# A change to a kernel

A Trainium2 kernel in Tile for eight cores. Each change is traced through the code before it is run; then its result is given, and at the end why.

## The inputs

From the reference program:

~~~python
D_MODEL = 1024
BATCH = 1
SEQ = 512
DEPTH = 2
GRID_W = 64
CTX_LEN = 256
ROPE_THETA = 10000.0
EPS = 1e-6
Q_BLOCK = 128
MLA_HEADS = 4
MLA_Q_RANK = 256
MLA_KV_RANK = 128
MLA_NOPE = 64
MLA_ROPE = 32
MLA_V = 64
DIFF_HEADS = 4
DIFF_QK = 32
DIFF_V = 2 * DIFF_QK
GQA_HEADS = 8
GQA_KV_HEADS = 2
GQA_DIM = 64
GQA_GROUP = GQA_HEADS // GQA_KV_HEADS
MIX_WIDTH = MLA_HEADS * MLA_V + DIFF_HEADS * DIFF_V + GQA_HEADS * GQA_DIM
FFN_HIDDEN = -(-8 * D_MODEL // (3 * 256)) * 256
IN_SIZES = (
    MLA_Q_RANK,
    MLA_KV_RANK + MLA_ROPE,
    DIFF_HEADS * 2 * DIFF_QK,
    DIFF_HEADS * 2 * DIFF_QK,
    DIFF_HEADS * DIFF_V,
    GQA_HEADS * GQA_DIM,
    GQA_KV_HEADS * GQA_DIM,
    GQA_KV_HEADS * GQA_DIM,
)
IN_WIDTH = sum(IN_SIZES)
MLA_SCALE = 1.0 / math.sqrt(MLA_NOPE + MLA_ROPE)
DIFF_SCALE = 1.0 / math.sqrt(DIFF_QK)
GQA_SCALE = 1.0 / math.sqrt(GQA_DIM)
kernel_name = "hymba_style_mla_diff_gqa_dit_block"
_drawn_inputs = setup_float32
def setup_float32(seed: int = 0) -> dict:
    key = jax.random.key(0)
    ks = iter(jax.random.split(key, 32))
    def nrm(shape, scale):
        return jax.random.normal(next(ks), shape, jnp.float32) * scale
    def gain(shape):
        return 1.0 + 0.05 * jax.random.normal(next(ks), shape, jnp.float32)
    D = D_MODEL
    return {
        "x": nrm((BATCH, SEQ, D), 1.0),
        "c": nrm((BATCH, D), 1.0),
        "ctx": nrm((BATCH, CTX_LEN, D), 1.0),
        "c_ctx": nrm((D,), 1.0),
        "w_ada": nrm((DEPTH, D, 6 * D), 0.5 * D ** -0.5),
        "b_ada": nrm((DEPTH, 6 * D), 0.01),
        "g_attn_pre": gain((DEPTH, D)),
        "g_attn_post": gain((DEPTH, D)),
        "w_in": nrm((DEPTH, D, IN_WIDTH), D ** -0.5),
        "g_mla_q": gain((DEPTH, MLA_Q_RANK)),
        "w_mla_qb": nrm((DEPTH, MLA_Q_RANK, MLA_HEADS * (MLA_NOPE + MLA_ROPE)), MLA_Q_RANK ** -0.5),
        "g_mla_kv": gain((DEPTH, MLA_KV_RANK)),
        "w_mla_kvb": nrm((DEPTH, MLA_KV_RANK, MLA_HEADS * (MLA_NOPE + MLA_V)), MLA_KV_RANK ** -0.5),
        "lambda_q1": nrm((DEPTH, DIFF_QK), 0.1),
        "lambda_k1": nrm((DEPTH, DIFF_QK), 0.1),
        "lambda_q2": nrm((DEPTH, DIFF_QK), 0.1),
        "lambda_k2": nrm((DEPTH, DIFF_QK), 0.1),
        "g_diff_sub": gain((DEPTH, DIFF_V)),
        "g_gqa_q": gain((DEPTH, GQA_DIM)),
        "g_gqa_k": gain((DEPTH, GQA_DIM)),
        "w_out": nrm((DEPTH, MIX_WIDTH, D), MIX_WIDTH ** -0.5),
        "g_ffn_pre": gain((DEPTH, D)),
        "g_ffn_post": gain((DEPTH, D)),
        "w_ffn_gate": nrm((DEPTH, D, FFN_HIDDEN), D ** -0.5),
        "w_ffn_up": nrm((DEPTH, D, FFN_HIDDEN), D ** -0.5),
        "w_ffn_down": nrm((DEPTH, FFN_HIDDEN, D), FFN_HIDDEN ** -0.5),
    }
def setup_float32(seed=0):
    import zlib
    import numpy as np
    out = dict(_drawn_inputs(seed))
    spreads = {}
    factors = {'g_attn_pre': 3.248,
     'g_attn_post': 2.794,
     'g_mla_q': 8.0,
     'g_mla_kv': 7.177,
     'lambda_q1': 7.352,
     'lambda_k1': 8.0,
     'lambda_q2': 7.781,
     'lambda_k2': 6.442,
     'g_diff_sub': 3.172,
     'g_gqa_q': 8.0,
     'g_gqa_k': 8.0,
     'g_ffn_post': 2.901}
    for name, (base, spread) in spreads.items():
        noise = np.random.default_rng([zlib.crc32(name.encode()), seed]).standard_normal(out[name].shape)
        drawn = base * np.exp(spread * noise) if base else spread * noise
        out[name] = __import__('jax').numpy.asarray(drawn.astype(out[name].dtype))
    for name, factor in factors.items():
        out[name] = (out[name] * factor).astype(out[name].dtype)
    return out
def setup_inputs():
    return {k: jnp.asarray(v).astype(jnp.bfloat16) for k, v in setup_float32(0).items()}
~~~

## The kernel

This version passes the check below. Parts that the changes do not touch are left out, as marked.

~~~python
import math
import numpy as np
import concourse.bass as bass
from concourse import mybir
BF = mybir.dt.bfloat16
H16 = mybir.dt.float16
F32 = mybir.dt.float32
ACT = mybir.ActivationFunctionType
ALU = mybir.AluOpType
AX = mybir.AxisListType
RG = [list(range(8))]
D = 1024
T = 96
NL = 64
EPS = 1e-6
MLA_SCALE = 1.0 / math.sqrt(96)
# ... lines 17 to 47 left out
def kernel(tc, ins, outs):
    nc = tc.nc
    V, S, G, PE = nc.vector, nc.scalar, nc.gpsimd, nc.tensor
# ... lines 51 to 55 left out
    with ExitStack() as es:
        P1 = es.enter_context(tc.sbuf_pool(name="persist", bufs=1))
        PW = es.enter_context(tc.sbuf_pool(name="weights", bufs=1))
        WK = es.enter_context(tc.sbuf_pool(name="work", bufs=1))
        PS = es.enter_context(tc.psum_pool(name="ps", bufs=2))
        def big(dt=F32):
            n = 512 if dt == F32 else 1024
            return PS.tile([128, 2, n], dt, name="big", tag="big", bufs=2)
        def st(dt=F32):
            return PS.tile([128, 512 if dt == F32 else 1024], dt, name="st", tag="st", bufs=4)
        def touch(dst, src):
            G.tensor_copy(dst, src)
        def exchange(pairs, n_sems=None, **kw):
            with tc.collective(
                replica_groups=RG, shared_outs=[o for o, _, _ in pairs], sems=len(pairs)
            ) as cc:
                incs = []
                for (o, i, pat), sem in zip(pairs, cc.sems):
                    incs.append(cc.remote_dma_broadcast_einops(o, i, remote_sem=sem, **pat))
                for (o, i, pat), sem, inc in zip(pairs, cc.sems, incs):
                    cc.wait_inc(sem, inc, acquire=[o])
        AG = dict(repeat="R p f -> S p R f")
        AGV = dict(repeat="R b t f -> S (R t) b f")
        A2A = dict(rearrange="R p S f -> S p R f")
        c2 = P1.tile([128, 2], BF, name="c2")
        nc.scalar.dma_start(out=c2[:, 0:1], in_=ins["c"][0].unsqueeze(1))
        nc.scalar.dma_start(out=c2[:, 1:2], in_=ins["c_ctx"].unsqueeze(1))
        vga = P1.tile([16, 128], BF, name="vga")
        nc.scalar.dma_start(out=vga[:], in_=ins["g_attn_pre"].rearrange("l (b p) -> (l b) p", p=128))
        tc.keep_in_program_order(S.preload_act_table_set("silu_and_others"))
# ... lines 86 to 96 left out
        identh = P1.tile([128, 128], H16, name="identh")
        nc.sync.dma_start(out=identh[:], in_=eye[:, :])
# ... lines 99 to 115 left out
        W_GROUPS = [
            ("kv1", [(256, 160), (1696, 256)]),
            ("kv2", [(672, 512)]),
            ("dq", [(416, 256)]),
            ("qa", [(0, 256)]),
            ("gq", [(1184, 512)]),
        ]
        def load_w_in(l, names, gate=None, tiles=None, skip=None):
            res = tiles if tiles is not None else {}
            src = ins["w_in"][l].rearrange("(k p) n -> p k n", p=128)
            for nm, parts in W_GROUPS:
# ... lines 127 to 133 left out
                for i, (c0, w) in enumerate(parts):
# ... lines 135 to 137 left out
                    for k in (0, 4) if w >= 512 else (0,):
# ... lines 139 to 141 left out
                        nc.sync.dma_start(out=t[:, k:ke, o : o + w], in_=src[:, k:ke, c0 : c0 + w])
# ... lines 143 to 145 left out
        def load_mla(l):
            wqb = PW.tile([128, 2, 384], BF, name=f"wqb{l}", tag="wqb")
            nc.sync.dma_start(out=wqb[:], in_=ins["w_mla_qb"][l].rearrange("(k p) n -> p k n", p=128))
            wkvb = PW.tile([128, 512], BF, name=f"wkvb{l}", tag="wkvb")
            nc.sync.dma_start(out=wkvb[:], in_=ins["w_mla_kvb"][l])
            return wqb, wkvb
        def load_w_out(l, gate):
# ... lines 153 to 155 left out
            src = ins["w_out"][l].rearrange("(k p) n -> p k n", p=128)
            for h in range(4):
                nc.sync.dma_start(out=t[:, 2 * h : 2 * h + 2], in_=src[:, 2 * h : 2 * h + 2])
            return t
        def load_ffn(l, gate):
# ... lines 161 to 167 left out
            touch(wd[0:1, 0:3, 0:1], gate.to_broadcast([1, 3, 1]) if False else gate.unsqueeze(1).to_broadcast([1, 3, 1]))
# ... lines 169 to 171 left out
        def load_ada(l, c0, c1, gate):
            touch(ada[l][0:1, c0 : c0 + 1], gate)
            nc.sync.dma_start(out=ada[l][:, c0:c1], in_=ins["w_ada"][l, :, c0:c1])
# ... lines 175 to 178 left out
        V.tensor_copy(ident[:], identh[:])
# ... lines 180 to 182 left out
        ktx = P1.tile([128, 8, 3, T], H16, name="KTX")
        V.memset(ktd[64:128], 0.0)
        V.memset(ktx[64:128], 0.0)
        ones = P1.tile([128, 128], BF, name="ones")
        V.memset(ones[:], 1.0)
        blk = P1.tile([128, 128], BF, name="blk")
        V.memset(blk[:], 0.0)
        V.memset(blk[0:64, 0:64], 1.0)
        V.memset(blk[64:128, 64:128], 1.0)
        epst = P1.tile([128, 1], F32, name="epst")
        V.memset(epst[:], EPS)
        vad = P1.tile([128, 6, 256], H16, name="VAD")
        vax = P1.tile([128, 6, 384], H16, name="VAX")
        ckt = P1.tile([128, 8, T], H16, name="CKT")
        ksd = P1.tile([64, 4, T], H16, name="KSD")
        ksx = P1.tile([64, 3, T], H16, name="KSX")
        qt = P1.tile([128, 10, 2 * T], H16, name="QT")
# ... lines 200 to 206 stand in the diff
        lsum = P1.tile([128, 2, 2], F32, name="lsum")
        lexp = P1.tile([128, 2, 2], F32, name="lexp")
        nlam = P1.tile([128, 2], F32, name="nlam")
        comb = P1.tile([128, 2, 96], H16, name="comb")
        gdsl = P1.tile([128, 2], F32, name="gdsl")
        def setup_rope():
            V.tensor_scalar(gq_b[:, :, 0], gq_b[:, :, 0], GQA_SCALE, None, ALU.mult)
            for l in range(2):
                for w in range(2):
                    V.tensor_mul(gtab[:, l, w, 0:64], rope[:, 64:128], gq_b[:, l, w])
                    V.tensor_mul(gtab[:, l, w, 64:96], rope[:, 128:160], gq_b[:, l, w, 32:64])
                    V.tensor_mul(gtab[:, l, w, 96:128], rope[:, 160:192], gq_b[:, l, w, 0:32])
            V.tensor_scalar(ropeq[:], rope[:, 0:64], DIFF_SCALE, None, ALU.mult)
        def setup_lam():
# ... lines 221 to 223 left out
            for l in range(2):
                li = 0.8 - 0.6 * math.exp(-0.3 * l)
                V.tensor_scalar(gdsl[:, l : l + 1], gds[:, l : l + 1], 1.0 - li, None, ALU.mult)
            S.activation(lexp[:], lsum[:], ACT.Exp)
            for l in range(2):
# ... lines 229 to 232 left out
                for w, o in ((64, 0), (32, 64)):
                    for q in range(128 // w):
                        p0 = w * q
                        blkI = identh[p0 : p0 + w, p0 : p0 + w]
                        dst = comb[p0 : p0 + w, l, o : o + w]
                        if q % 2 == 0:
                            G.tensor_copy(dst, blkI)
                        else:
                            V.tensor_scalar(dst, blkI, nl[p0 : p0 + w], None, ALU.mult)
        sc2 = P1.tile([128, 2], H16, name="sc2")
        S.activation(sc2[:], c2[:], ACT.Silu)
        tc.keep_in_program_order(S.preload_act_table_set("natural_log_exp_and_others"))
# ... lines 245 to 253 left out
        def ada_out(ps, nb, nm):
# ... lines 255 to 258 left out
            exchange([(ma[:], mp[:], AG)])
            return ma
        def ada_send(b0, nb, nm):
            ps = st()
            ada_mm(ps, b0, b0 + nb, b0)
            return ada_out(ps, nb, nm)
        def ada_recv(ma, b0, nb):
            mflat = mods[:, b0 : b0 + nb].rearrange("p b c -> p (b c)")
            V.tensor_reduce(out=mflat, in_=ma[:].rearrange("p r f -> p f r"), axis=AX.X, op=ALU.add)
            V.tensor_add(
                mods[:, b0 : b0 + nb], mods[:, b0 : b0 + nb],
                bT[:, b0 : b0 + nb].unsqueeze(2).to_broadcast([128, nb, 2]),
# ... lines 271 to 274 left out
        def spread(dst, src, nq):
            G.tensor_copy(dst[:, :, 0:NL], src[:, :, 0:1].to_broadcast([128, 8, NL]))
            if nq > NL:
                G.tensor_copy(dst[:, :, NL:T], src[:, :, 1:2].to_broadcast([128, 8, T - NL]))
        def prep_A(l, which):
# ... lines 280 to 284 left out
            V.tensor_mul(t[:], t[:], g.unsqueeze(2).to_broadcast([128, 8, 2]))
            ax = P1.tile([128, 8, T], H16, name="Ax", tag="Ax", bufs=1)
            bx = P1.tile([128, 8, T], H16, name="Bx", tag="Bx", bufs=1)
# ... lines 288 to 291 left out
        def prep_G(l, which):
# ... lines 293 to 296 left out
            V.tensor_mul(t[:], mod(l, part), g.unsqueeze(2).to_broadcast([128, 8, 2]))
# ... lines 298 to 300 left out
        def rstd_from(ps_ap, n, shape, nm, dt=F32):
            lnv = WK.tile(shape, F32, name=f"ln_{nm}", tag="s2k", bufs=6)
            S.activation(lnv[:], ps_ap, ACT.Ln, bias=epst[0 : shape[0]], scale=1.0 / n)
            r = WK.tile(shape, dt, name=f"rs_{nm}", tag="s2k", bufs=6)
            S.activation(r[:], lnv[:], ACT.Exp, scale=-0.5)
            return r
        def warm(ps, n):
            for _ in range(n):
                PE.matmul(ps[:, 0:512], lhsT=identh[:], rhs=wz[:], start=True, stop=True)
            return ps
        def sumsq_T(src, nq, nm):
            sq = WK.tile([128, 8, T], BF, name="sqT", tag="sqT", bufs=2)
            for h in range(2):
                S.activation(sq[:, 4 * h : 4 * h + 4, 0:nq], src[:, 4 * h : 4 * h + 4], ACT.Square)
            ps = warm(st(), 5)
# ... lines 316 to 327 left out
        load_w_in(0, ["kv2"], None, w_in[0])
        ma0 = ada_send(0, 16, "a0")
        g0 = sent["mp"][0:1, 0:1]
        load_w_in(0, ["kv1", "dq"], g0, w_in[0])
        load_vg()
        mla_w[0] = load_mla(0)
        load_w_in(0, ["qa"], g0, w_in[0])
        load_small()
        G.memset(qt[:], 0.0)
# ... lines 337 to 341 left out
        V.tensor_copy(xT[:], xv)
        rs0 = sumsq_T(xT[:], T, "attn")
        vps = big(BF)
        PE.transpose(vps[:, 0, 0:96], vb[:], ident[0:96, 0:96])
        PE.transpose(vps[:, 0, 96:112], vga[:], ident[0:16, 0:16])
        vecA = P1.tile([128, 112], F32, name="vecA")
        V.tensor_copy(vecA[:], vps[:, 0, 0:112])
        vecB = P1.tile([128, 54], F32, name="vecB")
        bT = vecA[:, 0:96]
        def gvec(i, l):
            return vecA[:, 96 + 8 * l : 104 + 8 * l] if i == 0 else vecB[:, 16 * i - 16 + 8 * l : 16 * i - 8 + 8 * l]
        def load_vecB():
# ... lines 354 to 368 stand in the diff
        def mla_trans(l, parts):
            wqb, wkvb, wv = parts
            wkT = P1.tile([64, 4, 128], H16, name=f"wkT{l}", tag="wkT")
            wqT = P1.tile([64, 4, 256], H16, name=f"wqT{l}", tag="wqT")
            tp, tq = st(H16), st(H16)
            for h in range(4):
                PE.transpose(tp[0:64, 128 * h : 128 * h + 128], wkvb[:, 128 * h : 128 * h + 64], identh[:])
            for h in range(4):
                for k in range(2):
                    PE.transpose(
                        tq[0:64, 256 * h + 128 * k : 256 * h + 128 * k + 128],
                        wqb[:, k, 96 * h : 96 * h + 64], identh[:],
                    )
            V.tensor_copy(wkT[:], tp[0:64, 0:512].rearrange("p (h c) -> p h c", h=4))
            S.copy(wqT[:], tq[0:64, 0:1024].rearrange("p (h c) -> p h c", h=4))
            return wqT, wkT
        def mla_prod(l, parts):
            wqT, wkT = parts
            cps = [st(), st()]
            for k in range(2):
                for h in range(4):
                    PE.matmul(
                        cps[k][:, 128 * h : 128 * h + 128], lhsT=wqT[:, h, 128 * k : 128 * k + 128],
                        rhs=wkT[:, h], start=True, stop=True,
                    )
            wc = P1.tile([128, 2, 512], H16, name=f"wc{l}", tag="wc")
            S.copy(wc[:, 0], cps[0][:])
            S.copy(wc[:, 1], cps[1][:])
            return wc
        wc = {}
        t0 = WK.tile([128, 8, T], F32, name="nm_t", tag="t32")
        for k0, k1, e in ((0, 5, V), (5, 8, G)):
            e.tensor_mul(t0[:, k0:k1], xT[:, k0:k1], rs0[:].unsqueeze(1).to_broadcast([128, k1 - k0, T]))
# ... lines 402 to 404 left out
        V.tensor_mul(a0s[:], a0s[:], gvec(0, 0).unsqueeze(2).to_broadcast([128, 8, 2]))
        h0 = WK.tile([128, 8, T], H16, name="hT", tag="hT")
        b0s = mod(0, 0)
        for k in (6, 7):
            for sg_, (c0, c1) in enumerate(((0, NL), (NL, T))):
                S.activation(
                    h0[:, k, c0:c1], t0[:, k, c0:c1], ACT.Identity, scale=a0s[:, k, sg_ : sg_ + 1],
                    bias=b0s[:, k, sg_ : sg_ + 1],
                )
        for k0, k1, e in ((0, 2, V), (4, 6, G), (2, 4, V)):
            for sg_, (c0, c1) in enumerate(((0, NL), (NL, T))):
                w = (128, k1 - k0, c1 - c0)
                e.tensor_mul(t0[:, k0:k1, c0:c1], t0[:, k0:k1, c0:c1], a0s[:, k0:k1, sg_ : sg_ + 1].to_broadcast(w))
            for sg_, (c0, c1) in enumerate(((0, NL), (NL, T))):
                w = (128, k1 - k0, c1 - c0)
                e.tensor_add(h0[:, k0:k1, c0:c1], t0[:, k0:k1, c0:c1], b0s[:, k0:k1, sg_ : sg_ + 1].to_broadcast(w))
        mla_parts = {}
        def add_norm(ys, l, which, nq, nxt, hook=None):
# ... lines 423 to 425 left out
            sq = WK.tile([128, 8, nq], BF, name="sqT", tag="sqT", bufs=2)
            hs = (slice(0, 4), slice(4, 8))
            for k0, k1, v in ys:
                S.activation(sq[:, k0:k1], v, ACT.Square)
            ps = warm(st(), 1)
# ... lines 431 to 435 left out
            def rb(r, n):
                return r[:].unsqueeze(1).to_broadcast([128, n, nq])
            def add(e, k0, k1, dst=None):
                e.tensor_add(
                    xT[:, k0:k1, 0:nq] if dst is None else dst, xT[:, k0:k1, 0:nq], u[:, k0:k1]
                )
            if nxt is None:
                xb = [WK.tile([128, 4, nq], BF, name="xb", tag="s2k", bufs=6) for _ in range(2)]
# ... lines 444 to 449 left out
            hT = WK.tile([128, 8, nq], H16, name="hT", tag="hT")
            sq = WK.tile([128, 8, nq], BF, name="sqT", tag="sqT", bufs=2)
            for h in range(2):
                V.tensor_mul(u[:, hs[h]], u[:, hs[h]], rb(rs, 4))
            add(G, 6, 8)
            add(V, 0, 4)
            add(V, 4, 6)
            for k0, k1 in ((0, 4), (4, 6), (6, 8)):
                S.activation(sq[:, k0:k1], xT[:, k0:k1, 0:nq], ACT.Square)
            for k0, k1 in ((0, 4), (4, 6), (6, 8)):
                V.tensor_mul(t[:, k0:k1], xT[:, k0:k1, 0:nq], ax[:, k0:k1, 0:nq])
            ps = warm(st(), 5)
            for k in range(8):
                PE.matmul(ps[:, 0:nq], lhsT=ones[:], rhs=sq[:, k], start=k == 0, stop=k == 7)
            rs = rstd_from(ps[:, 0:nq], D, [128, nq], "T", H16)
            if hook:
                hook()
            for h in range(2):
# ... lines 468 to 478 stand in the diff
            e.tensor_add(dst, t1[0:np_], t2[0:np_])
        def proj(t, hT, np_, w=0):
            ps = warm(st(), w)
            n = t.shape[2]
            for k in range(8):
                PE.matmul(ps[0:np_, 0:n], lhsT=hT[:, k, 0:np_], rhs=t[:, k], start=k == 0, stop=k == 7)
            return ps[0:np_]
        def stats(dst, src, scale):
            sq = WK.tile([T, 512], F32, name="sqq", tag="s2k", bufs=6)
            n = src.shape[1]
            S.activation(sq[0 : src.shape[0], 0:n], src, ACT.Square, scale=scale, accum_out=dst)
        def rstd_tok(m, nm):
            p, n = m.shape
            a_ = WK.tile([T, 16], F32, name="rt_l", tag=f"rl_{nm}")
            b_ = WK.tile([T, 16], F32, name="rt_r", tag=f"rr_{nm}")
            S.activation(a_[0:p, 0:n], m, ACT.Ln, bias=epst[0:p])
            S.activation(b_[0:p, 0:n], a_[0:p, 0:n], ACT.Exp, scale=-0.5)
            return b_
        for l in range(2):
            nq = T if l == 0 else NL
            W = w_in[l]
            vsd = WK.tile([T, 256], H16, name="vsd", tag="vsd")
            vsx = WK.tile([T, 384], H16, name="vsx", tag="vsx")
# ... lines 502 to 518 stand in the diff
            V.tensor_copy(ksd[:], tpb[0:64, 0 : 4 * T].rearrange("p (s t) -> p s t", s=4))
            exchange(
                [
                    (ktd[0:64].rearrange("p r s t -> p r (s t)"), ksd[:].rearrange("p s t -> p (s t)"), AG),
                    (vad[:], vsd[:].rearrange_multi_partition("(b t) f -> b t f", b=6), AGV),
                ]
# ... lines 525 to 546 stand in the diff
                for h in range(2):
                    V.tensor_copy(
                        qt[32 * h : 32 * h + 32, 2:6, o + w * h : o + w * h + w], ta[32 * h : 32 * h + 32, 0:4, a0 : a0 + w]
                    )
            rope_apply(kr[:, 0:32].unsqueeze(1), a[:, 128:160].unsqueeze(1), CCs, SSs, 1, T, V)
            rope_apply(
                heads(kr[:, 320:448], 2), gkn[:], gtab[:, l, 1, 0:64], gtab[:, l, 1, 64:128], 2, T, V
            )
            tpa = big(H16)[:, 0]
            PE.transpose(tpa[:, 0:T], ckn[:], identh[0:T, 0:T])
            for i, c0 in enumerate((0, 320, 384)):
                PE.transpose(tpa[0:64, T * (i + 1) : T * (i + 2)], kr[:, c0 : c0 + 64], identh[0:T, 0:T])
            cs = WK.tile([128, T], H16, name="cs", tag="cs")
# ... lines 560 to 590 stand in the diff
                mq, mq2 = st(), st()
                for k in range(2):
                    PE.matmul(
                        mq2[0:nq, 0:128], lhsT=qaT[:, k, 0:nq], rhs=heads(wqb[:, k], 4)[:, :, 64:96],
                        start=k == 0, stop=k == 1,
                    )
                for h in range(4):
                    for k in range(2):
                        PE.matmul(
                            mq[:, nq * h : nq * h + nq], lhsT=wc[l][:, k, 128 * h : 128 * h + 128],
                            rhs=qaT[:, k, 0:nq], start=k == 0, stop=k == 1,
                        )
                mqv = mq[:, 0 : 4 * nq].rearrange("p (h u t) -> p u h t", u=2, h=2)
                rope_apply(heads(qr[0:nq, 0:128], 4), heads(mq2[0:nq, 0:128], 4), CCs[0:nq], SSs[0:nq], 4, nq, V)
                accs["mqv"] = mqv
            def mla_ql():
                mqv = accs.pop("mqv")
                for o, a0, w in segs:
                    S.copy(ql[:, :, o : o + 2 * w].rearrange("p u (h t) -> p u h t", h=2), mqv[:, :, :, a0 : a0 + w])
            def mla_cols():
                tm = st(H16)[0:32].rearrange("p (s t) -> p s t", t=128)
                for h in range(4):
                    PE.transpose(tm[:, h, 0:nq], qr[0:nq, 32 * h : 32 * h + 32], identh[0:nq, 0:nq])
                for o, a0, w in segs:
                    V.tensor_copy(
                        qt[0:32, 0:2, o : o + 2 * w].rearrange("p u (h t) -> p u h t", h=2),
# ... lines 617 to 647 stand in the diff
                w_out[0] = load_w_out(0, g1)
            def next_loads_b():
                g2 = sent["mp"][0:1, 0:1]
                ffn_w[0] = load_ffn(0, g2)
                w_in[1] = load_w_in(1, ["kv1", "kv2"], g2)
                mla_w[1] = load_mla(1)
            def next_loads_c(g3):
                ada[1] = WK.tile([128, 6144], BF, name="ada1", tag="rv")
                for h in range(3):
                    load_ada(1, 2048 * h, 2048 * h + 2048, g3)
                load_w_in(1, ["dq", "qa", "gq"], g3, w_in[1])
                w_out[1] = load_w_out(1, g3)
# ... lines 660 to 665 left out
            CC = {0: 2, 1: 7, 2: 8, 3: 11, 4: 14}
            GRP = {"m": (0, 3), "d": (3, 9), "g0": (9, 12), "g1": (12, 15)}
            grp_of = lambda u: "m" if u < 2 else ("d" if u < 6 else ("g0" if u < 8 else "g1"))
            accs, P, PT = {}, {}, {}
            has_ctx = lambda u: l == 0 and u in (1, 3, 5, 7, 8)
            def kslot(u):
                return ktx[:, :, 0] if u < 2 else (ktd[:, :, u - 2] if u < 6 else ktx[:, :, 1 + (u - 6) // 2])
            def by_block(ap):
                return ap.rearrange("p r (b t) -> p b r t", t=16)
            def scores(u):
                f = big()[:].rearrange("p a n -> p (a n)")
                for o, t0, t1 in ((f[:, 0:512], 0, NL), (f[:, 512:768], NL, T)):
                    if u < 2:
                        PE.matmul(o, lhsT=ql[:, u, 0:128], rhs=by_block(ckt[:, :, t0:t1]), start=True, stop=False)
                    PE.matmul(o, lhsT=qt[:, u, 0:128], rhs=by_block(kslot(u)[:, :, t0:t1]), start=u >= 2, stop=True)
                if has_ctx(u):
                    for hh in range(2):
                        v = u - u % 2 + hh
                        o = f[64 * hh : 64 * hh + 64, 768:1024]
                        if v < 2:
                            PE.matmul(o, lhsT=ql[:, v, 128:192], rhs=by_block(ckt[:, :, NL:T]), start=True, stop=False)
                        PE.matmul(o, lhsT=qt[:, v, 128:192], rhs=by_block(kslot(v)[:, :, NL:T]), start=v >= 2, stop=True)
                V.tensor_reduce(out=nm[:, UC[u] : UC[u] + 1], in_=f[:, 0:768], axis=AX.X, op=ALU.max, negate=True)
                if has_ctx(u):
                    cc = CC[u // 2]
                    V.tensor_reduce(out=nm[:, cc : cc + 1], in_=f[:, 768:1024], axis=AX.X, op=ALU.max, negate=True)
                P[u] = f
            def probs(u):
                f = P[u]
                P[u] = p = WK.tile([128, 1024], H16, name="p", tag="p", bufs=3)
                parts = [(0, 768, UC[u])] + ([(768, 1024, CC[u // 2])] if has_ctx(u) else [])
                for c0, c1, cc in parts:
                    S.activation(
                        p[:, c0:c1], f[:, c0:c1], ACT.Exp, bias=nm[:, cc : cc + 1], accum_out=sm[:, cc : cc + 1]
                    )
            def trans(u):
                p = P.pop(u)
                tp = PT[u]
                for b_ in range(8 if has_ctx(u) else 6):
                    PE.transpose(tp[:, 128 * b_ : 128 * b_ + 128], p[:, 128 * b_ : 128 * b_ + 128], identh[:])
            def evac(u, e):
                n = 8 if has_ctx(u) else 6
                tp = PT[u]
                PT[u] = t = WK.tile([128, 8, 128], H16, name="pts", tag="pts", bufs=3)
                (V.tensor_copy if e is V else S.copy)(t[:, 0:n].rearrange("p b q -> p (b q)"), tp[:, 0 : 128 * n])
            def pv(u):
                t = PT.pop(u)
                g = grp_of(u)
                c0 = GRP[g][0]
                if g not in accs:
                    accs[g] = st()
                acc = accs[g]
                def vcol(b_, j):
                    return vad[:, b_, 64 * j : 64 * j + 64] if j < 4 else vax[:, b_, 64 * j - 256 : 64 * j - 192]
# ... lines 720 to 726 left out
                i = UC[u] - c0
# ... lines 728 to 732 left out
                if has_ctx(u):
                    i = CC[u // 2] - c0
# ... lines 735 to 745 left out
            def norm_y(g):
                c0, c1 = GRP[g]
                acc = accs.pop(g)
                if l == 1:
                    c1 -= 2 if g == "d" else 1
                n = c1 - c0
                V.reciprocal(sm[:, c0:c1], sm[:, c0:c1])
                V.tensor_mul(
                    y[:, c0:c1], acc[:, 0 : 64 * n].rearrange("p (i d) -> p i d", d=64),
                    sm[:, c0:c1].unsqueeze(2).to_broadcast([128, n, 64]),
                )
            def to_cols(g, yp):
                c0 = GRP[g][0]
                if g == "d":
                    for p in range(2):
# ... lines 761 to 764 left out
                        if l == 0:
                            for hh in range(2):
                                q = slice(64 * hh, 64 * hh + 64)
# ... lines 768 to 770 left out
                else:
                    PE.matmul(
                        yp[:, :, 0:NL], lhsT=y[:, c0 : c0 + 2].rearrange("p i d -> p (i d)"), rhs=identh[:],
                        start=True, stop=True,
                    )
                    if l == 0:
                        for hh in range(2):
                            q = slice(64 * hh, 64 * hh + 64)
                            PE.matmul(yp[q, :, NL:T], lhsT=y[q, c0 + 2], rhs=identh[q, q], start=True, stop=True)
            def cols(g):
                if g == "m":
                    accs["yb"] = big()
                accs["y" + g] = t = accs["yb"][:, 0] if g == "m" else (accs["yb"][:, 1] if g == "g0" else st()[:])
                to_cols(g, t[:, 0 : 2 * nq].rearrange("p (c t) -> p c t", c=2))
            def d_square():
                accs["dsq"] = dsq = WK.tile([128, 2 * nq], BF, name="dsq", tag="dsq")
                S.activation(dsq[:], accs["yd"][:, 0 : 2 * nq], ACT.Square)
            def d_sum():
                PE.matmul(accs["yd"][:, 256 : 256 + 2 * nq], lhsT=blk[:], rhs=accs["dsq"][:], start=True, stop=True)
            def d_rstd():
                accs["rd"] = rstd_from(accs["yd"][:, 256 : 256 + 2 * nq], 64, [128, 2 * nq], "d")
            def d_out():
                V.scalar_tensor_tensor(
                    yT[:, 2:4].rearrange("p b t -> p (b t)"), accs["yd"][:, 0 : 2 * nq], gdsl[:, l : l + 1],
                    accs["rd"][:], ALU.mult, ALU.mult,
                )
# ... lines 797 to 803 stand in the diff
                def mods_mm(b0, b1):
                    ada_mm(accs["d"][:, 384:512], b0, b1, 16)
                def mods_send():
                    accs["ma"] = ada_out(accs["d"][:, 384:512], 32, "a1")
                def mods_recv():
# ... lines 809 to 835 stand in the diff
                if i == 9:
                    d_sum()
                if i + 2 < 10:
                    scores(order[i + 2])
                trans(u)
                if i == 9:
                    cols("g0")
                if i > 0:
                    pv(order[i - 1])
                for f in extra.get(i, ()):
                    f()
            wt = w_out[l]
# ... lines 848 to 862 left out
            norm_y("g1")
# ... lines 864 to 866 left out
            cols("g1")
            copy_cols("g1", 6)
            w_out_part((2, 3, 6, 7))
            if l == 0:
                def hook():
                    S.preload_act_table_set("silu_and_others")
                    mla_parts[1] = mla_scale(1)
                    warm(st(), 5)
            else:
                def hook():
                    S.preload_act_table_set("silu_and_others")
                    warm(st(), 8)
            hf = add_norm([(4 * i, 4 * i + 4, wo[:, i, 0 : 4 * nq]) for i in range(2)], l, "attn", nq, (l, "ffn"), hook)
            HF = WK.tile([128, 8, 8, nq], H16, name="HF", tag="HF", bufs=1)
# ... lines 881 to 885 left out
            for k0, k1 in HP:
# ... lines 887 to 891 left out
                pairs.append((v.rearrange("p r k t -> p r (k t)"), hf[:, k0:k1].rearrange("p k t -> p (k t)"), AG))
            exchange(pairs)
            if l == 0:
                wc[1] = mla_prod(1, mla_trans(1, mla_parts[1]))
# ... lines 896 to 900 left out
            at = WK.tile([128, 3, 8, nq], H16, name="at", tag="at", bufs=1)
# ... lines 902 to 910 left out
            def swiglu(ps, blk_, r0, r1):
                m = msz[blk_]
                sg = WK.tile([128, 512], F32, name="sg", tag="s2k", bufs=6)
                S.activation(sg[0:m, 0:n], ps[0][0:m, 0:n], ACT.Silu)
                V.tensor_mul(at[0:m, blk_, r0:r1].rearrange("p r t -> p (r t)"), sg[0:m, 0:n], ps[1][0:m, 0:n])
            for r0, r1 in hv:
                if r0 == 0:
                    b0, b1 = big(), big()
                    pss = [(b0[:, 0], b0[:, 1]), (b1[:, 0], b1[:, 1]), (st(), st())]
# ... lines 920 to 933 left out
            S.preload_act_table_set("natural_log_exp_and_others")
            MP = ((0, 4), (4, 6), (6, 8))
            sbf = WK.tile([128, 64 * nq], H16, name="sb", tag="HF", bufs=1)
            rvf = WK.tile([128, 64 * nq], H16, name="rv", tag="rv", bufs=1)
# ... lines 938 to 943 left out
            for i, (m0, m1) in enumerate(MP):
                for m in range(m0, m1):
                    for hi_, (r0, r1) in enumerate(hv):
                        ps = st()
# ... lines 948 to 953 left out
                        src = ps[:, 0:n].rearrange("p (r t) -> p r t", t=nq)
                        if (m + hi_) % 2 == 0:
                            V.tensor_copy(sb[i][:, r0:r1, m - m0], src)
                        else:
                            S.copy(sb[i][:, r0:r1, m - m0], src)
            exchange(
# ... lines 960 to 967 left out
            for i, (m0, m1) in enumerate(MP):
                fs.append((m0, m1, st()[:, 0 : (m1 - m0) * nq]))
                for R in range(8):
                    PE.matmul(
                        fs[i][2], lhsT=identh[:], rhs=rv[i][:, R].rearrange("p m t -> p (m t)"),
                        start=R == 0, stop=R == 7,
                    )
            hT = add_norm(fs, l, "ffn", nq, (1, "attn") if l == 0 else None)
# ... lines 976 to 979 left out
        for h in range(2):
            ps = st(BF)
            for k in range(4):
                PE.transpose(ps[0:NL, 128 * k : 128 * k + 128], hT[h][:, k], ident[:])
            t = WK.tile([NL, 512], BF, name="ot", tag="s2k", bufs=6)
            (S.copy if h == 0 else V.tensor_copy)(t[:], ps[0:NL, 0:512])
            ot.append(t)
        exchange([(oa[:, h], ot[h][:], AG) for h in range(2)])
# ... lines 988 to 991 left out
~~~

## The check

Each version is built for the chip and then run in the instruction-level simulator with its race detector on. The run must end, and the outputs must be finite and agree with the reference within bounds. A version can fail by a data race, a semaphore race, a deadlock, NaN or inf, wrong values, a read of memory that it has not written, or a refusal by the build. The simulator fills memory that was never written with NaN and refuses most reads of bytes that still belong to an earlier tile. Tile gives a tile its slot at its first write; tiles of one tag take their slots in the order in which the code first writes them, while other ready work may be reordered; a deadlock over slots is found when the kernel is built. The race detector takes semaphore waits and drains, with what follows from them, as order. Queue order serves between TensorE's matmuls and transposes, except in the row-tile case below; on another engine it does not order a compute instruction's write after an earlier compute instruction's read, whatever the distance. It also counts as data races, when nothing orders them, two engines on one PSUM bank and 32-partition quadrant, reads included; two matmuls from different row tiles of one tiling mode into one bank and quadrant; and two Pool instructions in which different Q7 cores both read or both write the same 16 partitions, the cores being counted from each operand's start partition. A wait on an engine's compute instruction covers its earlier compute instructions. Most reads of SBUF or PSUM bytes last written under another tensor's name are refused, padding included.

## Change 1, to the kernel above

~~~diff
--- before.py
+++ after.py
@@ -200,7 +200,7 @@
         ql = P1.tile([128, 2, 2 * T], H16, name="QL")
         kr = P1.tile([T, 448], H16, name="kr")
         V.memset(kr[:, 32:64], 0.0)
-        gtab = P1.tile([T, 2, 2, 128], H16, name="gtab")
+        gtab = P1.tile([T, 2, 2, 128], F32, name="gtab")
         ropeq = P1.tile([T, 64], F32, name="ropeq")
         CCs, SSs = rope[:, 0:32], rope[:, 32:64]
         lprod = P1.tile([128, 2, 2, 32], F32, name="lprod")
@@ -354,15 +354,21 @@
             t = st(BF)
             PE.transpose(t[:, 0:54], vg[:], ident[0:54, 0:54])
             V.tensor_copy(vecB[:], t[:, 0:54])
+            V.tensor_scalar(vecB[:, 48:52], vecB[:, 48:52], MLA_SCALE, None, ALU.mult)
         def mla_scale(l):
             wqr, wkr = mla_w[l]
             wqb = P1.tile([128, 2, 384], H16, name=f"wqs{l}", tag="wqs")
             wkvb = P1.tile([128, 512], H16, name=f"wks{l}", tag="wks")
             for k in range(2):
-                V.tensor_scalar(
-                    wqb[:, k], wqr[:, k], vecB[:, 48 + 2 * l + k : 49 + 2 * l + k], MLA_SCALE, ALU.mult, ALU.mult
-                )
-            V.tensor_scalar(wkvb[:], wkr[:], vecB[:, 52 + l : 53 + l], None, ALU.mult)
+                gk = vecB[:, 48 + 2 * l + k : 49 + 2 * l + k]
+                if l == 0:
+                    S.activation(wqb[:, k], wqr[:, k], ACT.Copy, scale=gk)
+                else:
+                    V.tensor_scalar(wqb[:, k], wqr[:, k], gk, None, ALU.mult)
+            if l == 0:
+                S.activation(wkvb[:], wkr[:], ACT.Copy, scale=vecB[:, 52 + l : 53 + l])
+            else:
+                V.tensor_scalar(wkvb[:], wkr[:], vecB[:, 52 + l : 53 + l], None, ALU.mult)
             wv = P1.tile([128, 4, 64], H16, name=f"wv{l}", tag="wv")
             G.tensor_copy(wv[:], wkvb[:].rearrange("p (h d) -> p h d", h=4)[:, :, 64:128])
             return wqb, wkvb, wv
@@ -468,11 +474,11 @@
                 V.tensor_mul(t[:, hs[h]], t[:, hs[h]], rb(rs, 4))
                 V.tensor_add(hT[:, hs[h]], t[:, hs[h]], bx[:, hs[h], 0:nq])
             return hT
-        def rope_apply(dst, src, cc, ss, n, np_, e):
+        def rope_apply(dst, src, cc, ss, n, np_, e, dt=F32):
             d = src.shape[2]
             h = d // 2
-            t1 = WK.tile([T, n, d], H16, name="rp1", tag="s2k", bufs=6)
-            t2 = WK.tile([T, n, d], H16, name="rp2", tag="s2k", bufs=6)
+            t1 = WK.tile([T, n, d], dt, name="rp1", tag="s2k", bufs=6)
+            t2 = WK.tile([T, n, d], dt, name="rp2", tag="s2k", bufs=6)
             V.tensor_mul(t1[0:np_], src, cc.unsqueeze(1).to_broadcast([np_, n, d]))
             V.tensor_mul(t2[0:np_, :, 0:h], src[:, :, h:d], ss[:, 0:h].unsqueeze(1).to_broadcast([np_, n, h]))
             V.tensor_mul(t2[0:np_, :, h:d], src[:, :, 0:h], ss[:, h:d].unsqueeze(1).to_broadcast([np_, n, h]))
@@ -502,17 +508,21 @@
             hT = h0 if l == 0 else hT
             def heads(ap, h):
                 return ap.rearrange("p (h d) -> p h d", h=h)
-            b = proj(W["kv2"], hT, T, 4)
+            b = proj(W["kv2"], hT, T, 8 if l == 0 else 4)
             a = proj(W["kv1"], hT, T)
+            dq = proj(W["dq"], hT, nq)
             if l == 0:
                 setup_rope()
-            rope_apply(heads(kr[:, 64:320], 8), heads(b[:, 0:256], 8), CCs, SSs, 8, T, V)
+            rope_apply(heads(kr[:, 64:320], 8), heads(b[:, 0:256], 8), CCs, SSs, 8, T, V, H16)
             S.copy(vsd[:], b[:, 256:512])
             stat = WK.tile([T, 3], F32, name="stat", tag="stat")
             stats(stat[:, 0:1], a[:, 0:128], 128**-0.5)
             for g in range(2):
                 stats(stat[:, 1 + g : 2 + g], a[:, 160 + 64 * g : 224 + 64 * g], 0.125)
             rk = rstd_tok(stat[:], "k")
+            if l == 0:
+                load_vecB()
+                mla_parts[0] = mla_scale(0)
             tpb = big(H16)[:, 0]
             for s in range(4):
                 PE.transpose(tpb[0:64, T * s : T * s + T], kr[:, 64 + 64 * s : 128 + 64 * s], identh[0:T, 0:T])
@@ -525,22 +535,18 @@
             )
             if l == 0:
                 load_w_in(0, ["gq"], ksd[0:1, 0, 0:1], w_in[0])
-            dq = proj(W["dq"], hT, nq)
             segs = ((0, 0, NL), (128, NL, T - NL))[: 2 if l == 0 else 1]
             st8 = WK.tile([T, 16], F32, name="st8", tag="st8")
             qr = WK.tile([T, 896], H16, name="qr", tag="qr")
-            rope_apply(heads(qr[0:nq, 128:384], 8), heads(dq[:, 0:256], 8), ropeq[0:nq, 0:32], ropeq[0:nq, 32:64], 8, nq, V)
+            rope_apply(heads(qr[0:nq, 128:384], 8), heads(dq[:, 0:256], 8), ropeq[0:nq, 0:32], ropeq[0:nq, 32:64], 8, nq, V, H16)
             ta = big(H16)[0:64, 0].rearrange("p (s t) -> p s t", t=128)
             for p in range(4):
                 PE.transpose(ta[:, p, 0:nq], qr[0:nq, 128 + 64 * p : 192 + 64 * p], identh[0:nq, 0:nq])
             if l == 1:
                 prep_A(1, "ffn")
-            else:
-                load_vecB()
-                mla_parts[0] = mla_scale(0)
             ckn = WK.tile([T, 128], H16, name="ckn", tag="ckn")
             V.tensor_scalar(ckn[:], a[:, 0:128], rk[:, 0:1], None, ALU.mult)
-            gkn = WK.tile([T, 2, 64], H16, name="gkn", tag="gkn")
+            gkn = WK.tile([T, 2, 64], F32, name="gkn", tag="gkn")
             V.tensor_mul(gkn[:], heads(a[:, 160:288], 2), rk[:, 1:3].unsqueeze(2).to_broadcast([T, 2, 64]))
             S.copy(vsx[:, 256:384], a[:, 288:416])
             for o, a0, w in segs:
@@ -560,31 +566,11 @@
             V.tensor_copy(cs[:], tpa[:, 0:T])
             V.tensor_copy(ksx[:], tpa[0:64, T : 4 * T].rearrange("p (s t) -> p s t", s=3))
             wqb, _, wv = mla_parts[l]
-            vm = st()
-            PE.matmul(vm[0:T, 0:256], lhsT=cs[:], rhs=wv[:].rearrange("p h d -> p (h d)"), start=True, stop=True)
-            S.copy(vsx[:, 0:256], vm[0:T, 0:256])
-            exchange(
-                [
-                    (ckt[:], cs[:], AG),
-                    (ktx[0:64].rearrange("p r s t -> p r (s t)"), ksx[:].rearrange("p s t -> p (s t)"), AG),
-                    (vax[:], vsx[:].rearrange_multi_partition("(b t) f -> b t f", b=6), AGV),
-                ]
-            )
-            qa = proj(W["qa"], hT, nq)
-            stats(st8[0:nq, 8:9], qa[:, 0:256], 1.0 / 16)
-            rqa = rstd_tok(st8[0:nq, 8:9], "qa")
-            qan = WK.tile([T, 256], H16, name="qan", tag="qan")
-            S.activation(qan[0:nq], qa[:, 0:256], ACT.Copy, scale=rqa[0:nq, 0:1])
-            qaT = WK.tile([128, 2, T], H16, name="qaT", tag="qaT")
-            def qa_cols():
-                qtp = st(H16)
-                for k in range(2):
-                    PE.transpose(qtp[:, T * k : T * k + nq], qan[0:nq, 128 * k : 128 * k + 128], identh[0:nq, 0:nq])
-                S.copy(qaT[:, :, 0:nq], qtp[:, 0 : 2 * T].rearrange("p (k t) -> p k t", k=2)[:, :, 0:nq])
             def gq_proj():
-                gq = accs["gq"] = proj(W["gq"], hT, nq)
+                accs["gq"] = proj(W["gq"], hT, nq)
+            def gq_stats():
                 sqq = WK.tile([T, 512], F32, name="sqq", tag="s2k", bufs=6)
-                S.activation(sqq[0:nq], gq, ACT.Square, scale=0.125)
+                S.activation(sqq[0:nq], accs["gq"], ACT.Square, scale=0.125)
                 V.tensor_reduce(out=st8[0:nq, 0:8], in_=heads(sqq[0:nq], 8), axis=AX.X, op=ALU.add)
                 accs["rq"] = rstd_tok(st8[0:nq, 0:8], "q")
             def mla_q():
@@ -617,31 +603,33 @@
                         tm[:, 0:4, a0 : a0 + w].rearrange("p (h u) t -> p u h t", h=2),
                     )
             def gq_rope():
-                gqn = WK.tile([T, 8, 64], H16, name="gqn", tag="s2k", bufs=6)
+                gqn = WK.tile([T, 8, 64], F32, name="gqn", tag="s2k", bufs=6)
                 gq, rq = accs.pop("gq"), accs.pop("rq")
                 V.tensor_mul(gqn[0:nq], heads(gq, 8), rq[0:nq, 0:8].unsqueeze(2).to_broadcast([nq, 8, 64]))
                 cc, ss = gtab[0:nq, l, 0, 0:64], gtab[0:nq, l, 0, 64:128]
-                t1 = WK.tile([T, 8, 64], H16, name="rp1", tag="s2k", bufs=6)
-                t2 = WK.tile([T, 8, 64], H16, name="rp2", tag="s2k", bufs=6)
-                G.tensor_mul(t1[0:nq], gqn[0:nq], cc.unsqueeze(1).to_broadcast([nq, 8, 64]))
-                for c0, c1 in ((0, 32), (32, 0)):
-                    G.tensor_mul(
-                        t2[0:nq, :, c0 : c0 + 32], gqn[0:nq, :, c1 : c1 + 32],
-                        ss[:, c0 : c0 + 32].unsqueeze(1).to_broadcast([nq, 8, 32]),
-                    )
-                G.tensor_add(heads(qr[0:nq, 384:896], 8), t1[0:nq], t2[0:nq])
-            def gq_cols():
+                for g in range(2):
+                    q = slice(4 * g, 4 * g + 4)
+                    t1 = WK.tile([T, 4, 64], F32, name="rp1", tag="s2k", bufs=6)
+                    t2 = WK.tile([T, 4, 64], F32, name="rp2", tag="s2k", bufs=6)
+                    G.tensor_mul(t1[0:nq], gqn[0:nq, q], cc.unsqueeze(1).to_broadcast([nq, 4, 64]))
+                    for c0, c1 in ((0, 32), (32, 0)):
+                        G.tensor_mul(
+                            t2[0:nq, :, c0 : c0 + 32], gqn[0:nq, q, c1 : c1 + 32],
+                            ss[:, c0 : c0 + 32].unsqueeze(1).to_broadcast([nq, 4, 32]),
+                        )
+                    G.tensor_add(heads(qr[0:nq, 384:896], 8)[:, q], t1[0:nq], t2[0:nq])
+            def gq_cols(g):
                 accs["tb"] = tb = st(H16)[0:64].rearrange("p (s t) -> p s t", t=128)
-                for h in range(8):
-                    PE.transpose(tb[:, h, 0:nq], qr[0:nq, 384 + 64 * h : 448 + 64 * h], identh[0:nq, 0:nq])
-            def gq_copy():
+                for h in range(4):
+                    c0 = 384 + 256 * g + 64 * h
+                    PE.transpose(tb[:, h, 0:nq], qr[0:nq, c0 : c0 + 64], identh[0:nq, 0:nq])
+            def gq_copy(g):
                 tb = accs.pop("tb")
                 for o, a0, w in segs:
-                    for par in range(2):
-                        S.copy(
-                            qt[0:64, 6 + par : 10 : 2, o : o + 2 * w].rearrange("p g (h t) -> p g h t", h=2),
-                            tb[:, par:8:2, a0 : a0 + w].rearrange("p (g h) t -> p g h t", h=2),
-                        )
+                    S.copy(
+                        qt[0:64, 6 + 2 * g : 8 + 2 * g, o : o + 2 * w].rearrange("p r (h t) -> p r h t", h=2),
+                        tb[:, 0:4, a0 : a0 + w].rearrange("p (h r) t -> p r h t", r=2),
+                    )
             def next_loads():
                 g1 = ckt[0:1, 0, 0:1]
                 load_ada(0, 2048, 6144, g1)
@@ -797,7 +785,7 @@
             def copy_cols(g, c):
                 S.copy(yT[:, c : c + 2].rearrange("p b t -> p (b t)"), accs["y" + g][:, 0 : 2 * nq])
             extra = {
-                1: [mla_cols], 3: [gq_cols], 5: [lambda: norm_y("d")], 7: [lambda: cols("d"), lambda: norm_y("m")],
+                0: [mla_q], 1: [mla_cols, gq_stats, gq_rope], 3: [lambda: gq_cols(0)], 5: [lambda: norm_y("d"), lambda: gq_cols(1)], 7: [lambda: cols("d"), lambda: norm_y("m")],
                 8: [d_square, lambda: cols("m"), lambda: norm_y("g0")],
             }
             if l == 0:
@@ -809,27 +797,45 @@
                     ada_recv(accs["ma"], 16, 32)
                     prep_G(0, "attn")
                     prep_A(0, "ffn")
-                next_loads()
+                def prod0():
+                    wc[0] = mla_prod(0, mtr)
+                extra[0] = [prod0, mla_q, gq_proj]
                 extra[2] = [lambda: mods_mm(16, 27), setup_lam]
                 extra[3] += [lambda: mods_mm(27, 38)]
                 extra[4] = [lambda: mods_mm(38, 48), mods_send, next_loads_b]
             scores(order[0])
-            qa_cols()
-            if l == 0:
+            vm = st()
+            PE.matmul(vm[0:T, 0:256], lhsT=cs[:], rhs=wv[:].rearrange("p h d -> p (h d)"), start=True, stop=True)
+            S.copy(vsx[:, 0:256], vm[0:T, 0:256])
+            exchange(
+                [
+                    (ckt[:], cs[:], AG),
+                    (ktx[0:64].rearrange("p r s t -> p r (s t)"), ksx[:].rearrange("p s t -> p (s t)"), AG),
+                    (vax[:], vsx[:].rearrange_multi_partition("(b t) f -> b t f", b=6), AGV),
+                ]
+            )
+            qa = proj(W["qa"], hT, nq)
+            stats(st8[0:nq, 8:9], qa[:, 0:256], 1.0 / 16)
+            rqa = rstd_tok(st8[0:nq, 8:9], "qa")
+            qan = WK.tile([T, 256], H16, name="qan", tag="qan")
+            S.activation(qan[0:nq], qa[:, 0:256], ACT.Copy, scale=rqa[0:nq, 0:1])
+            qaT = WK.tile([128, 2, T], H16, name="qaT", tag="qaT")
+            qtp = st(H16)
+            for k in range(2):
+                PE.transpose(qtp[:, T * k : T * k + nq], qan[0:nq, 128 * k : 128 * k + 128], identh[0:nq, 0:nq])
+            S.copy(qaT[:, :, 0:nq], qtp[:, 0 : 2 * T].rearrange("p (k t) -> p k t", k=2)[:, :, 0:nq])
+            if l == 0:
+                next_loads()
                 mtr = mla_trans(0, mla_parts[0])
             scores(order[1])
-            gq_proj()
-            gq_rope()
+            if l == 1:
+                gq_proj()
             for i, u in enumerate(order):
                 probs(u)
-                if i == 0:
-                    if l == 0:
-                        wc[0] = mla_prod(0, mtr)
-                    mla_q()
                 if i == 1:
                     mla_ql()
-                if i == 4:
-                    gq_copy()
+                if i in (4, 6):
+                    gq_copy(i // 2 - 2)
                 if i > 0:
                     evac(order[i - 1], S if i in (3, 5, 7) else V)
                 PT[u] = st(H16)
~~~

### Trace

1. Hunks in order.
 - `gtab` [T,2,2,128] goes from H16 to F32, 1024 to 2048 bytes per partition.
 - `load_vecB` scales `vecB[:, 48:52]` in place by `MLA_SCALE`. `mla_scale` drops that factor and, for l=0, uses ScalarE `ACT.Copy` with pointer scales.
 - `rope_apply` gains `dt=F32` for rp1/rp2 (tag s2k). Two calls keep H16.
 - The `dq` projection (tag st) moves up beside `b` and `a`; `b` gets 8 warm matmuls when l=0. `load_vecB`/`mla_scale(0)` move before `tpb`. `gkn` becomes F32.
 - The `vm` matmul, second exchange and `qa` move behind `scores(order[0])`. `gq_proj` splits into `gq_proj`/`gq_stats`.
 - `gq_rope` works in F32 with two groups of 4 heads. `gq_cols`/`gq_copy` take `g`.
 - `extra[0]` now runs `mla_q`, and for l=0 `prod0`, `mla_q`, `gq_proj`. `next_loads` moves after the exchange. `gq_copy` runs at i=4 and i=6.

2. Does scaling `vecB[:, 48:52]` hit another reader? `gvec(i, l)` for i=1..3 reads columns 0..47, and `mla_scale` reads 48+2l+k, which is 48..51, once each for q. Columns 52 and 53 feed `wkvb` and are not scaled. `load_vecB` is called only under `if l == 0`, so the scaling happens once, before `mla_scale(0)` and before the hook's `mla_scale(1)`. The product weight*g*MLA_SCALE is unchanged.

3. Are the new ScalarE operands legal? `S.activation(wqb[:, k], wqr[:, k], ACT.Copy, scale=gk)` takes a bf16 SBUF input, H16 SBUF output and a [128,1] F32 scale. The Trainium skill's ScalarE page allows a per-partition pointer scale, and lists copy among the functions in every table set, so no set switch can strand it. `wv` is then copied by GpSimd from `wkvb` in SBUF, all on partition 0; it depends on the ScalarE write through the tile. Closed.

4. SBUF: s2k tiles are at most `sqq` [T,512] F32 = 2048 bytes already. The new `gqn` [T,8,64] F32 is 512*4 = 2048, and the halves are 4*64*4 = 1024. `rope_apply` in F32 is used with n*d = 32, 128 and 128, at most 512 bytes. So the slot does not grow. `gtab` adds 1024 bytes and `gkn` 256 bytes. The total cannot be formed from the printed lines; growth is about 1.25 KiB.

5. PSUM tag st has 4 slots. Can the head of the layer jam? First writes are `b`, `a`, `dq`, then `t` of `load_vecB`: exactly 4. `b` ends with the rope and the `vsd` copy, `t` with the `vecB` copy, `dq` with its rope, `a` with the copy to `vsx[:, 256:384]`. None of those readers needs a later st tile: `tpb`, `ta`, `tpa` are big tiles. The next st tile is `vm`, which may reuse any of these. In l=1 only three are held. No cycle.

6. The big tag, 2 slots: `tpb`, `ta`, `tpa`, then `scores(order[0])`, `scores(order[1])`. `ta` frees after the `qt[32*h...]` copies, `tpa` after `cs` and `ksx`, all written earlier in the code. `scores(order[0])` no longer follows the second exchange, so does it read `ckt`, `ktx` or `ql` too early? `order` is in left-out lines. `norm_y("d")` at i=5 runs after `pv(order[4])`, so the four d units lie within order[0..4]. `norm_y("g0")` at i=8 needs units 6 and 7 by order[7]. An MLA unit cannot be order[0], since `ql` was filled at i=1 before the change as well. Thus, since the `qt` slots of units 6 to 9 are filled only by `gq_copy` from i=4 on, order[0] is a d unit reading `ktd` and `qt[:, 2:6]`, both written by then.

7. Exchange ordering: the second send now may wait on PE work waiting for the first exchange. All cores send `ksd`/`vsd` before any of this, so no send of the first depends on a receive of the second. `next_loads` reads `g1 = ckt[0:1, 0, 0:1]`. It is called after `exchange([(ckt[:], ...)])`, so the touch follows the acquire of `ckt`. `load_w_in(0, ["gq"], ksd...)` stays before. `dq` weights come from `load_w_in(0, ["kv1", "dq"], g0, ...)`, earlier than the moved projection; for l=1 from `next_loads_c`. Closed.

8. st slots before the loop, l=0: `vm`, `qa`, `qtp`, `tp`, `tq`. `vm` frees at the `vsx` copy, `qa` at `qan`, `qtp` at `qaT`, each before needing another. `mtr` is assigned before the loop, and `prod0` reads it only when called at i=0.

9. Trip i=0, l=0: `PT[u0]`, then `cps[0]`, `cps[1]`, then `mq2` (written first), `mq`, `gq`. After `PT`, two cps and `mq2`, all four slots are held; `mq` takes a cps slot after `S.copy(wc[:, 0], ...)`, and `gq` another after the second copy. Neither copy waits on `mq` or `gq`. `wc[0]` is set by `prod0` before `mla_q` in the same list.
 Trip i=1: `mla_ql` frees `mq`, `evac` frees PT0, then PT1, the d accumulator, `tm`, with `gq` live: 4. `mla_cols` frees `tm`; `gq_rope` frees `gq`.
 For l=1, `gq` is held from before the loop: at i=0 `gq`, PT0, `mq2`, `mq` = 4, and i=1 is the same as above. No stall that cannot clear.

10. Later trips: i=3 leaves acc d, PT3, `tb`; i=4 frees `tb` at `gq_copy(0)`. At i=5: d, PT5, acc m, and `norm_y("d")` precedes `gq_cols(1)` in the list; even counting d, that is 4. i=6: `gq_copy(1)` since 6//2-2 = 1. i=7: m, PT7, g0, `yd` = 4, as before. `accs["tb"]` is popped before the second set, so the key is not overwritten live.

11. Do the scores find `qt` filled? Units 6 and 7 are scored at i=4 and i=5, after `gq_copy(0)` wrote `qt[0:64, 6:8]`. Units 8 and 9 are scored at i=6 and i=7, after `gq_copy(1)` at the top of i=6 wrote slots 8:10. The context part at u=8 reads v=8 and 9, both in group 1; u=7 reads 6 and 7, both in group 0.
 Index map: old slot 6+par+2g held head 4g+2h+par. New `"p (h r) t -> p r h t"` puts local head 2h+r, that is 4g+2h+r, in slot 6+2g+r. The same map. `gq_cols` takes c0 = 384+256g+64h, ending at 896 for g=1, h=3; in range.

12. `gq_rope` on GpSimd: all operands are SBUF and start at partition 0, so each Q7 core stays with its own partitions. `t2` columns 0:32 and 32:64 are both written before the add. `gqn` is produced on VectorE from PSUM with `rq` in SBUF, one PSUM tensor input. s2k slots: `sqq`, `gqn` and four halves make 6; `sqq` ends at the reduce and each pair at its add, so there is no circular wait.

13. `gq_stats` on ScalarE and the VectorE read in `gq_rope` touch the same PSUM bank, but `gq_rope` needs `rq`, which follows from that ScalarE read. `st8` columns 0:8 and column 8 are disjoint. F32 intermediates only raise accuracy.

14. No fault is found. The riskiest new access is the scoring of units 8 and 9 against `qt` slots 8 and 9, closed by `if i in (4, 6): gq_copy(i // 2 - 2)` standing ahead of `scores(order[i + 2])`. What remains open is the unseen SBUF total against 1.25 KiB of growth. The forecast is a pass.

Verdict before the run: it passes the check (chance of passing: 85 in 100).

### Result

The version passed the check.

## Why change 1 passed

A near version read memory that it had not written, or went out of bounds:

~~~text
concourse.bass_interp.WorkerFailure: Worker process crashed during simulation: 1 (exit code 1), 3 (exit code 1), 4 (exit code 1), 5 (exit code 1), 6 (exit code 1), 7 (exit code 1), 8 (exit code 1)
Worker 1 raised RuntimeError: Attempt to read data for sbuf tensor CKT_147 (id: 26) accessed memory that's uninitialized
(The other workers' errors are in this exception's `raised`, and on stderr.)
~~~

From that version to this one:

~~~diff
--- before.py
+++ after.py
@@ -798,5 +798,4 @@
                     prep_G(0, "attn")
                     prep_A(0, "ffn")
-                next_loads()
                 def prod0():
                     wc[0] = mla_prod(0, mtr)
@@ -827,4 +826,5 @@
             S.copy(qaT[:, :, 0:nq], qtp[:, 0 : 2 * T].rearrange("p (k t) -> p k t", k=2)[:, :, 0:nq])
             if l == 0:
+                next_loads()
                 mtr = mla_trans(0, mla_parts[0])
             scores(order[1])
~~~

The place where it could most easily have broken is the moved load block. `next_loads` takes `g1 = ckt[0:1, 0, 0:1]` as its gate, and in layer 0 those bytes have only one printed writer, the peers' pushes of `(ckt[:], cs[:], AG)`.

The change moves that exchange to behind `scores(order[0])`. The old call of `next_loads()` stood before `scores(order[0])`, so leaving it there puts the read of `ckt` ahead of the exchange in program order. `wait_inc` by default executes nothing and holds no engine: with `acquire=[o]` this core's later reads and writes of that buffer wait for the count, but an earlier read does not wait for the pushes.

The near version did exactly this: `next_loads()` sits above `def prod0()`, and its run ended with `Attempt to read data for sbuf tensor CKT_147 (id: 26) accessed memory that's uninitialized`. Its two differing hunks only move this call, so the message ties to it. The message names no instruction, but the printed use that the call makes of `ckt` is as a gate, which `load_ada` reads in `touch(ada[l][0:1, c0 : c0 + 1], gate)`.

Here `next_loads()` stands after the exchange and the `qaT` copy, so the gate read follows the acquire. The rule comes from the code and the collective's acquire semantics; the message shows the lack of it.

On a chip. No chip run of this version is shown, and a pass in the simulator leaves that open.

The trace in hindsight. Step 7 decided it: "the touch follows the acquire of `ckt`", which is the near version's point of failure. The last step instead ranked the scoring of units 8 and 9 as riskiest, so the real risk was closed but not singled out.

Step 10's count at i=5 holds: d, PT5, m and `tb` make 4. Step 5 is false in one detail: `a` does not end with the copy to `vsx[:, 256:384]`, because the later `rope_apply(kr[:, 0:32].unsqueeze(1), a[:, 128:160].unsqueeze(1), CCs, SSs, 1, T, V)` still reads it. That call takes no `st` tile, so the step's conclusion stands.

Step 6 inferred `order` from left-out lines. Step 4 left the SBUF total open; the accepted build settles that, and it also settles that the slots of steps 9 and 10 do not deadlock.

To carry over. When an exchange moves later in the code, check every read of its destination, gate copies for loads included, and see that each still comes after the exchange that acquires it.
